# A change to a kernel

A Trainium2 kernel in Tile. Each change is traced through the code before it is run; then its result is given, and at the end why.

## The inputs

From the reference program:

~~~python
D_MODEL = 2048
BATCH = 1
SEQ = 256
DEPTH = 1
CHUNK = 64
N_MEM = 256
HG_WIDTH = D_MODEL // 2
HG_KDIM = 128
HG_HEADS = HG_WIDTH // HG_KDIM
HG_VDIM = HG_WIDTH // HG_HEADS
LRU_WIDTH = D_MODEL // 2
LRU_BLOCKS = 8
LRU_BLOCK = LRU_WIDTH // LRU_BLOCKS
CONV_WIDTH = 4
LRU_C = 8.0
XA_HEADS = 4
XA_HEAD_DIM = D_MODEL // XA_HEADS
D_FF = 256 * ((8 * D_MODEL // 3 + 255) // 256)
N_BRANCH = 2
IN_COLS = 4 * HG_WIDTH + 2 * LRU_WIDTH + N_BRANCH * D_MODEL
EPS = 1e-6
kernel_name = 'hybrid_hgrn2_rglru_gated_merge_macaron'
~~~

The reference program's inputs, by name, type and shape:

~~~text
x: float32 [1, 256, 2048]
mem: float32 [1, 256, 2048]
ffn1_norm: float32 [1, 2048]
ffn1_w_up: float32 [1, 2048, 11264]
ffn1_w_down: float32 [1, 5632, 2048]
mix_norm: float32 [1, 2048]
w_in: float32 [1, 2048, 10240]
b_gate: float32 [1, 2, 2048]
hgrn_lb_logits: float32 [2, 1024]
hgrn_norm: float32 [1, 1024]
conv_w: float32 [1, 4, 1024]
conv_b: float32 [1, 1024]
lru_wa: float32 [1, 8, 128, 128]
lru_ba: float32 [1, 1024]
lru_wx: float32 [1, 8, 128, 128]
lru_bx: float32 [1, 1024]
lru_lambda: float32 [1, 1024]
w_branch_a: float32 [1, 1024, 2048]
w_branch_b: float32 [1, 1024, 2048]
w_out: float32 [1, 2048, 2048]
xattn_norm: float32 [1, 2048]
mem_norm: float32 [1, 2048]
xattn_wq: float32 [1, 2048, 2048]
xattn_wkv: float32 [1, 2048, 4096]
xattn_wo: float32 [1, 2048, 2048]
ffn2_norm: float32 [1, 2048]
ffn2_w_up: float32 [1, 2048, 11264]
ffn2_w_down: float32 [1, 5632, 2048]
final_norm: float32 [2048]
~~~

## The kernel

This version passes the check below.

~~~python
from contextlib import ExitStack, contextmanager
from itertools import count
import concourse.bass as bass
import concourse.tile as tile
from concourse import mybir
from concourse._compat import with_exitstack
F32 = mybir.dt.float32
F32R = mybir.dt.float32r
ACT = mybir.ActivationFunctionType
ALU = mybir.AluOpType
P = 128
T = 256
D = 2048
KT = D // P
DFF = 5632
FT = DFF // P
NU = DFF // 256
NB = FT // 4
FAST = 13
EPS = 1e-6
HEADS = 4
HD = D // HEADS
LEVELS = [1, 2, 4, 8, 16, 32, 64]
BACC = {"dynamic_dma_scratch_size": 1024}
VEC = {}
_at = 0
for _name, _n in [
    ("ffn1_norm", 16), ("mix_norm", 16), ("xattn_norm", 16), ("mem_norm", 16),
    ("ffn2_norm", 16), ("final_norm", 16), ("hgrn_norm", 8), ("gate_a", 16),
    ("gate_b", 16), ("lb0", 8), ("lb1", 8), ("lam", 8), ("conv_w", 32),
    ("conv_b", 8), ("ba", 8), ("bx", 8),
    ("ident", P), ("masks", 64 * 5),
]:
    VEC[_name] = (_at, _n)
    _at += _n
NVEC = _at
def ffn_order(fast):
    left = {"fast": fast, "up": NU - fast}
    begun = {"fast": None, "up": None}
    out, ended, down = [], [], []
    names = count()
    blocks = seen = 0
    def step(kind):
        if begun[kind] is None:
            begun[kind] = [next(names), 0]
            left[kind] -= 1
        g, i = begun[kind]
        out.append((kind, g, i))
        begun[kind] = [g, i + 1]
        if i == 3:
            ended.append(g)
            begun[kind] = None
    total = 4 * (NU + NB)
    while len(out) < total:
        fasts = sum(e[0] == "fast" for e in out)
        more = left["fast"] or begun["fast"]
        if more and fasts * (total - 12) < 4 * fast * (len(out) - 3):
            step("fast")
            continue
        if not down and not begun["up"]:
            ready = seen // 2 - blocks
            if ready >= 2 or (ready and not left["up"] and not more):
                n = min(2, ready)
                down = [("down", blocks, n, c, b) for c in range(4) for b in range(blocks, blocks + n)]
                blocks += n
        seen = len(ended)
        if down:
            out.append(down.pop(0))
        elif left["up"] or begun["up"]:
            step("up")
        elif more:
            step("fast")
    number = {g: i for i, g in enumerate(ended)}
    return [(e[0], number[e[1]], e[2]) if e[0] != "down" else e for e in out]
@with_exitstack
def block_kernel(ctx: ExitStack, tc: tile.TileContext, xT, xin, memT, vec, gfin, lruw, wu1, wd1, win, wv,
                 wab, wout, wq, wk, wvm, wo, wu2, wd2, out_):
    nc = tc.nc
    pe, dve, act, sp = nc.tensor, nc.vector, nc.scalar, nc.sync
    def pool(name, bufs, **kw):
        return ctx.enter_context(tc.tile_pool(name=name, bufs=bufs, **kw))
    const = pool("const", 1)
    rawp = pool("raw", 3)
    slots = pool("slots", 26)
    small = pool("small", 2)
    psum = pool("psum", 8, space=bass.MemoryType.PSUM)
    scoped = {}
    @contextmanager
    def scope(**pools):
        with ExitStack() as inner:
            for name, bufs in pools.items():
                scoped[name] = inner.enter_context(tc.tile_pool(name=name, bufs=bufs, reuse_waits="tile"))
            yield
            scoped.clear()
    def slot(dt=F32, name="slot"):
        return slots.tile([P, 1024], dt, name=name, tag="slot")
    def t1(name="t1"):
        return scoped["tmp"].tile([P, T], F32, name=name, tag="t1")
    def bank(name="acc"):
        return psum.tile([P, 512], F32, name=name, tag="acc")
    vt = const.tile([P, NVEC], F32, name="vt")
    small_n = VEC["ident"][0]
    sp.dma_start(vt[:, :small_n], vec[:, :small_n])
    def col(name, i=0, n=1):
        a = VEC[name][0] + i
        return vt[:, a:a + n]
    ones = const.tile([P, P], F32, name="ones")
    dve.memset(ones, 1.0)
    eps = const.tile([P, 1], F32, name="eps")
    act.activation(eps, ones[:, :1], ACT.Copy, scale=EPS)
    xt = [const.tile([P, 4 * T], F32, name=f"x{q}") for q in range(4)]
    x = [xt[k // 4][:, (k % 4) * T:(k % 4 + 1) * T] for k in range(KT)]
    ident = col("ident", 0, P)
    def split(h, l, raw):
        act.activation(h, raw, ACT.Copy)
        dve.tensor_tensor(out=l, in0=raw, in1=h.bitcast(F32), op=ALU.subtract)
    def load(src, n):
        raw = rawp.tile([P, 2048], F32, name="raw", tag="raw")
        sp.dma_start(raw[:, :n], src)
        out = []
        for a in range(0, n, 1024):
            c = min(1024, n - a)
            h = scoped["wh"].tile([P, 1024], F32R, name="wh", tag="wh")
            l = scoped["wl"].tile([P, 1024], F32R, name="wl", tag="wl")
            split(h[:, :c], l[:, :c], raw[:, a:a + c])
            out.append((h, l))
        return out
    plan, ahead = [], []
    def plan_columns(name, w, which):
        plan.extend(((name, i), w[i], 2048) for i in which)
    def plan_rows(name, w, g):
        plan.extend(((name, g, kq), w[g, kq], 2048) for kq in range(4))
    for hf in range(2):
        for base in (8, 0):
            plan_columns("in", win, range(base + hf * 4, base + hf * 4 + 4))
        plan_rows("v", wv, hf)
        plan_columns("in", win, range(16 + hf * 4, 20 + hf * 4))
    for hf in range(2):
        for base in (24, 32):
            plan_columns("in", win, range(base + hf * 4, base + hf * 4 + 4))
    for m in range(KT):
        plan_columns("in", win, (40 + m, 56 + m))
    for name, w in (("ab", wab), ("out", wout), ("q", wq), ("k", wk)):
        plan_columns(name, w, range(KT))
    for g in range(4):
        plan_rows("mv", wvm, g)
    plan_columns("o", wo, range(KT))
    def weights(*key):
        while plan and len(ahead) < 2:
            k, src, n = plan.pop(0)
            ahead.append((k, load(src, n)))
        k, w = ahead.pop(0)
        assert k == key, (k, key)
        return w
    def wtile(w, k):
        h, l = w[k // 8]
        c = (k % 8) * P
        return h[:, c:c + P], l[:, c:c + P]
    def partial(acc, x, h, l, start, stop):
        pe.matmul(acc, h, x, start=start, stop=False)
        pe.matmul(acc[:, :T], l, x[:, :T], start=False, stop=stop)
    def product(xs, w, k0=0, n=None):
        n = len(xs) if n is None else n
        acc = bank()
        for k in range(n):
            h, l = wtile(w, k0 + k)
            partial(acc, xs[k], h, l, k == 0, k == n - 1)
        return acc
    def summed(acc, out=None, by=None):
        lo = t1("lo")
        act.activation(lo, acc[:, T:], ACT.Copy)
        out = t1("sum") if out is None else out
        dve.tensor_tensor(out=out, in0=acc[:, :T], in1=lo, op=ALU.add)
        if by is not None:
            dve.tensor_tensor(out=out, in0=out, in1=by, op=ALU.mult)
        return out
    class Operands:
        def __init__(self):
            self.tiles = []
            self.cur = None
        def new(self):
            if len(self.tiles) % 2 == 0:
                self.cur = slot(F32R, "ops")
            t = self.cur[:, (len(self.tiles) % 2) * 512:][:, :512]
            self.tiles.append(t)
            return t
        def add(self, src, gain=None):
            t = self.new()
            if gain is None:
                act.activation(t[:, :T], src, ACT.Copy)
                dve.tensor_tensor(out=t[:, T:], in0=src, in1=t[:, :T].bitcast(F32), op=ALU.subtract)
            else:
                act.activation(t[:, :T], src, ACT.Copy, scale=gain)
                dve.scalar_tensor_tensor(out=t[:, T:], in0=src, scalar=gain, in1=t[:, :T].bitcast(F32),
                                         op0=ALU.mult, op1=ALU.subtract)
            return t
    class Squares:
        def __init__(self):
            self.ss = None
        def add(self, src):
            if self.ss is None:
                self.ss = small.tile([P, T], F32, name="ss", tag="ss")
                act.activation(self.ss, src, ACT.Square)
            else:
                s = t1("sq")
                act.activation(s, src, ACT.Square)
                dve.tensor_tensor(out=self.ss, in0=self.ss, in1=s, op=ALU.add)
        def rstd(self):
            acc = bank()
            pe.matmul(acc[:, :T], ones, self.ss, start=True, stop=True)
            std = t1("std")
            act.activation(std, acc[:, :T], ACT.Sqrt, bias=eps, scale=1.0 / D)
            r = small.tile([P, T], F32, name="rstd", tag="rstd", bufs=3)
            dve.reciprocal(out=r, in_=std)
            return r
        def rstd_tokens(self):
            acc = bank()
            for t in range(2):
                pe.matmul(acc[:, t:t + 1], self.ss[:, t * P:(t + 1) * P], ones[:, :1], start=True, stop=True)
            std = small.tile([P, 2], F32, name="stdt", tag="stdt")
            act.activation(std, acc[:, :2], ACT.Sqrt, bias=eps, scale=1.0 / D)
            r = small.tile([P, 2], F32, name="rtok", tag="rtok")
            dve.reciprocal(out=r, in_=std)
            return r
    def residual(acc, m, by):
        for half in (acc[:, :T], acc[:, T:]):
            dve.scalar_tensor_tensor(out=x[m], in0=half, scalar=by, in1=x[m], op0=ALU.mult, op1=ALU.add)
    FFN_POOLS = dict(h=3, l=3, td=2, ev=1, hd=2, tmp=4)
    class TokenSquares:
        def __init__(self):
            self.ss = small.tile([P, 8], F32, name="sst", tag="sst")
        def add(self, c):
            for t in range(2):
                name = "hd" if "hd" in scoped else "tmp2"
                junk = scoped[name].tile([P, 512], F32, name="junk", tag=name)
                act.activation(junk, xt[c][:, t * 512:(t + 1) * 512], ACT.Square,
                               accum_out=self.ss[:, t * 4 + c:t * 4 + c + 1])
        def rstd_tokens(self):
            std = small.tile([P, 2], F32, name="stdt", tag="stdt")
            dve.tensor_reduce(out=std, in_=self.ss.rearrange("p (t c) -> p t c", t=2), axis=mybir.AxisListType.X,
                              op=ALU.add)
            act.activation(std, std, ACT.Sqrt, bias=eps, scale=1.0 / D)
            r = small.tile([P, 2], F32, name="rtok", tag="rtok")
            dve.reciprocal(out=r, in_=std)
            return r
    def by_feature(r):
        diag = t1("diag")
        for t in range(2):
            dve.tensor_scalar(out=diag[:, t * P:(t + 1) * P], in0=ident, scalar1=r[:, t:t + 1], scalar2=None,
                              op0=ALU.mult)
        acc = bank()
        pe.matmul(acc[:, :T], ones, diag, start=True, stop=True)
        o = small.tile([P, T], F32, name="rstd", tag="rstd", bufs=3)
        act.activation(o, acc[:, :T], ACT.Copy)
        return o
    def feature_major(c):
        accs = [bank(), bank()]
        for m in range(4):
            for t in range(2):
                pe.transpose(accs[m // 2][:, m % 2 * T + t * P:][:, :P], xt[c][:, t * 512 + m * P:][:, :P], ident)
        for i, acc in enumerate(accs):
            act.activation(xt[c][:, i * 512:(i + 1) * 512], acc, ACT.Copy)
    def token_major_x(c):
        accs = [bank(), bank()]
        for t in range(2):
            for m in range(4):
                pe.transpose(accs[t][:, m * P:(m + 1) * P], xt[c][:, m * T + t * P:][:, :P], ident)
        for t, acc in enumerate(accs):
            act.activation(xt[c][:, t * 512:(t + 1) * 512], acc, ACT.Copy)
    def operand_pairs(src, gain, q, xg):
        out = []
        for i in range(2):
            for z in range(2):
                k = 2 * i + z
                act.activation(xg[i][:, z * T:][:, :T], src[:, k * T:(k + 1) * T], ACT.Copy,
                               scale=col(gain, 4 * q + k))
            h = slot(F32R, "xh")
            l = slot(F32R, "xl") if FAST else h[:, 512:]
            split(h[:, :512], l[:, :512], xg[i][:, :512])
            out.append((h, l))
        def fast():
            for s, (h, l) in zip(xg, out):
                for o, a, b, op in ((4, 1, 3, ALU.add), (5, 4, 0, ALU.subtract), (6, 1, 0, ALU.subtract),
                                    (7, 2, 5, ALU.subtract)):
                    o, a, b = (s[:, j * P:(j + 1) * P] for j in (o, a, b))
                    dve.tensor_tensor(out=o, in0=a, in1=b, op=op)
                split(h[:, 512:], l[:, 512:], s[:, 512:])
        return out, fast if FAST else lambda: None
    def split_pool(name):
        return scoped[name].tile([P, 2048], F32R, name=name, tag=name)
    def prepare(e, wu, wd, cuts=1):
        raw = rawp.tile([P, 2048], F32, name="raw", tag="raw")
        src = wd[e[4], e[3]] if e[0] == "down" else wu[e[1], e[2]]
        if e[0] != "fast":
            h, l = split_pool("h"), split_pool("l")
            n = 2048 // cuts
            for a in range(0, 2048, n):
                sp.dma_start(raw[:, a:a + n], src[:, a:a + n])
                split(h[:, a:a + n], l[:, a:a + n], raw[:, a:a + n])
            return h, l
        sp.dma_start(raw, src)
        out = []
        for i in range(2):
            b = raw[:, i * 1024:(i + 1) * 1024]
            td = scoped["td"].tile([P, 1024], F32, name="td", tag="td")
            b12, b22, b21 = b[:, :T], b[:, 512:768], b[:, 768:]
            dve.tensor_tensor(out=td[:, :512].rearrange("p (i n) -> p i n", i=2),
                              in0=b12[:, None, :].broadcast_to([P, 2, T]),
                              in1=b[:, 256:768].rearrange("p (i n) -> p i n", i=2), op=ALU.subtract)
            dve.tensor_tensor(out=td[:, 512:768], in0=b22, in1=td[:, :T], op=ALU.subtract)
            dve.tensor_tensor(out=td[:, 768:], in0=b21, in1=td[:, 512:768], op=ALU.subtract)
            h, l = split_pool("h"), split_pool("l")
            split(h[:, :768], l[:, :768], b[:, 256:])
            split(h[:, 768:1792], l[:, 768:1792], td)
            out.append((h, l))
        return out
    def three(acc, a, b, ca, cb, n, start, stop):
        (ah, al), (bh, bl) = a, b
        ah, al = ah[:, ca:ca + P], al[:, ca:ca + P]
        bh, bl = bh[:, cb:cb + n], bl[:, cb:cb + n]
        first = pe.matmul(acc, ah, bh, start=start, stop=False)
        pe.matmul(acc, al, bh, start=False, stop=False)
        return first, pe.matmul(acc, ah, bl, start=False, stop=stop)
    SEVEN = [(2, 2, 0, 0), (5, 5, 0, 1), (6, 4, 3, 0), (0, 0, 2, 0), (4, 3, 2, 1), (7, 1, 1, 1), (3, 6, 1, 0)]
    in_order = mybir.DependencyInfo(mybir.DependencyClass.NoSync, mybir.DependencyReason.DATA)
    def ffn(order, wu, wd, pairs, sq, then, before=()):
        hids = {}
        accs = {}
        ahead = []
        todo = list(order)
        rstd = None
        def activate(g, gate, up):
            nonlocal rstd
            if rstd is None:
                rstd = sq.rstd_tokens()
            hid = scoped["hd"].tile([P, 512], F32, name="hid", tag="hd")
            for t in range(2):
                sg = t1("sg")
                act.activation(sg, gate[t], ACT.Silu, scale=rstd[:, t:t + 1])
                dve.scalar_tensor_tensor(out=hid[:, t * T:(t + 1) * T], in0=up[t], scalar=rstd[:, t:t + 1], in1=sg,
                                         op0=ALU.mult, op1=ALU.mult)
            acc = bank()
            for z in range(2):
                for t in range(2):
                    pe.transpose(acc[:, z * T + t * P:][:, :P], hid[:, t * T + z * P:][:, :P], ident)
            o = slot(F32R, "hidop")
            ov = o.rearrange("p (z s c) -> p z s c", z=2, s=2)
            av = acc.rearrange("p (z c) -> p z c", z=2)
            act.activation(ov[:, :, 0], av, ACT.Copy)
            dve.tensor_tensor(out=ov[:, :, 1], in0=av, in1=ov[:, :, 0].bitcast(F32), op=ALU.subtract)
            hids[g] = o
        for e in order:
            while todo and len(ahead) < 2:
                i = len(order) - len(todo)
                if i < len(before):
                    before[i]()
                ahead.append(prepare(todo.pop(0), wu, wd, 4 if before and i == 0 else 1))
            w = ahead.pop(0)
            kind = e[0]
            if kind == "fast":
                g, piece = e[1:]
                if piece == 0:
                    accs[g] = [bank() for _ in range(4)]
                bk = accs[g]
                for i in range(2):
                    p = 2 * piece + i
                    for j, (a, b, n, half) in enumerate(SEVEN):
                        begins = p == 0 and all(o[2] != n for o in SEVEN[:j])
                        ends = p == 7 and all(o[2] != n for o in SEVEN[j + 1:])
                        m = three(bk[n][:, half * T:(half + 1) * T], pairs[p], w[i], a * P, b * T, T, begins, ends)
                        if j:
                            tc.add_manual_dep(m[0].ins, last.ins.name, in_order, reason="same bank")
                        last = m[1]
                if piece == 3:
                    c = t1("c")
                    act.activation(c, bk[2][:, :T], ACT.Copy)
                    ev = scoped["ev"].tile([P, 1280], F32, name="ev", tag="ev")
                    two = lambda v: v.rearrange("p (i n) -> p i n", i=2)
                    dve.tensor_tensor(out=two(ev[:, :512]), in0=two(bk[0]), in1=c[:, None, :].broadcast_to([P, 2, T]),
                                      op=ALU.add)
                    dve.tensor_tensor(out=ev[:, 512:768], in0=bk[3][:, :T], in1=ev[:, 256:512], op=ALU.add)
                    dve.tensor_tensor(out=two(ev[:, 768:]), in0=bk[2][:, None, T:].broadcast_to([P, 2, T]),
                                      in1=two(ev[:, 256:768]), op=ALU.add)
                    dve.tensor_tensor(out=ev[:, 512:1024], in0=bk[1], in1=ev[:, 512:1024], op=ALU.add)
                    activate(g, (ev[:, :T], ev[:, 512:768]), (ev[:, 768:1024], ev[:, 1024:]))
            elif kind == "up":
                g, piece = e[1:]
                if piece == 0:
                    accs[g] = [bank(), bank()]
                for k in range(4):
                    a = pairs[2 * piece + k // 2]
                    for t in range(2):
                        three(accs[g][t], a, w, k % 2 * T + t * P, k * 512, 512, piece + k == 0, piece + k == 6)
                if piece == 3:
                    activate(g, [b[:, T:] for b in accs[g]], [b[:, :T] for b in accs[g]])
            else:
                first, n, c, block = e[1:]
                if block == first:
                    accs["down"] = [bank(), bank()]
                for k in range(4):
                    o = hids[2 * block + k // 2]
                    a = o[:, k % 2 * 512:][:, :512]
                    for t in range(2):
                        three(accs["down"][t], (a[:, :T], a[:, T:]), w, t * P, k * 512, 512,
                              block == first and k == 0, block == first + n - 1 and k == 3)
                if block == first + n - 1:
                    for t in range(2):
                        o = xt[c][:, t * 512:(t + 1) * 512]
                        dve.scalar_tensor_tensor(out=o, in0=accs["down"][t], scalar=0.5, in1=o, op0=ALU.mult,
                                                 op1=ALU.add)
                    if block == NB - 1:
                        then(c)
    pairs1, sq1 = [], TokenSquares()
    fast1 = []
    def head_x(q):
        src = scoped["td"].tile([P, 1024], F32, name="xf", tag="td")
        n = 256 if q == 0 else 1024
        for a in range(0, 1024, n):
            sp.dma_start(src[:, a:a + n], xT[:, q * 1024 + a:][:, :n])
        new, fast = operand_pairs(src, "ffn1_norm", q, [slot(name="xg") for _ in range(2)])
        pairs1.extend(new)
        fast1.append(fast)
    def head_rest():
        sp.dma_start(vt[:, small_n:], vec[:, small_n:])
        for c in range(4):
            for t in range(2):
                sp.dma_start(xt[c][:, t * 512:(t + 1) * 512], xin[t * P:(t + 1) * P, c * 512:(c + 1) * 512])
            sq1.add(c)
        for f in fast1:
            f()
    head = [lambda q=q: head_x(q) for q in range(4)] + [head_rest]
    par = const.tile([P, 96], F32, name="par")
    lb, oml, c8, nc8 = (par[:, i * 8:(i + 1) * 8] for i in range(4))
    w = [par[:, 32 + i * 8:40 + i * 8] for i in range(8)]
    def parameters():
        l0, l1, lam = col("lb0", 0, 8), col("lb1", 0, 8), col("lam", 0, 8)
        dve.tensor_tensor(out=w[0], in0=l0, in1=l1, op=ALU.max)
        dve.tensor_tensor(out=w[1], in0=l0, in1=w[0], op=ALU.subtract)
        dve.tensor_tensor(out=w[2], in0=l1, in1=w[0], op=ALU.subtract)
        act.activation(w[1], w[1], ACT.Exp)
        act.activation(w[2], w[2], ACT.Exp)
        dve.tensor_tensor(out=w[2], in0=w[1], in1=w[2], op=ALU.add)
        dve.reciprocal(out=w[2], in_=w[2])
        dve.tensor_tensor(out=lb, in0=w[1], in1=w[2], op=ALU.mult)
        dve.tensor_scalar(out=oml, in0=lb, scalar1=-1.0, scalar2=1.0, op0=ALU.mult, op1=ALU.add)
        act.activation(w[3], lam, ACT.Abs)
        act.activation(w[3], w[3], ACT.Exp, scale=-1.0)
        dve.tensor_scalar(out=w[4], in0=w[3], scalar1=2.0, scalar2=None, op0=ALU.add)
        dve.reciprocal(out=w[4], in_=w[4])
        dve.tensor_tensor(out=w[4], in0=w[3], in1=w[4], op=ALU.mult)
        dve.tensor_tensor(out=w[5], in0=w[4], in1=w[4], op=ALU.mult)
        dve.tensor_scalar(out=w[6], in0=w[5], scalar1=1.0 / 19, scalar2=None, op0=ALU.mult)
        for k in range(8, 0, -1):
            dve.scalar_tensor_tensor(out=w[6], in0=w[6], scalar=1.0 / (2 * k + 1), in1=w[5],
                                     op0=ALU.add, op1=ALU.mult)
        dve.scalar_tensor_tensor(out=w[6], in0=w[6], scalar=1.0, in1=w[4], op0=ALU.add, op1=ALU.mult)
        dve.tensor_scalar(out=w[7], in0=lam, scalar1=0.0, scalar2=None, op0=ALU.min)
        dve.scalar_tensor_tensor(out=w[7], in0=w[6], scalar=-2.0, in1=w[7], op0=ALU.mult, op1=ALU.add)
        dve.tensor_scalar(out=c8, in0=w[7], scalar1=8.0, scalar2=None, op0=ALU.mult)
        dve.tensor_scalar(out=nc8, in0=w[7], scalar1=-8.0, scalar2=None, op0=ALU.mult)
    xs2, sq2 = Operands(), TokenSquares()
    order1 = ffn_order(FAST)
    def to_mix(c):
        if c == 0:
            parameters()
        sq2.add(c)
        feature_major(c)
        for m in range(4 * c, 4 * c + 4):
            xs2.add(x[m], col("mix_norm", m))
    with scope(**FFN_POOLS):
        ffn(order1, wu1, wd1, pairs1, sq1, to_mix, head)
    middle = ExitStack()
    middle.enter_context(scope(wh=4, wl=4, tmp=10, tmp2=2, scores=1, extra=2))
    xs = xs2.tiles
    side = []
    def pump(n):
        while n > 0 and side:
            try:
                next(side[0])
                n -= 1
            except StopIteration:
                side.pop(0)
    def heads(t):
        return t.rearrange("p (h t) -> p h t", h=4)
    Q, F, G, XB, GB = ({} for _ in range(5))
    v = [scoped["extra"].tile([P, 1024], F32, name=f"v{t}", tag="extra") for t in range(2)]
    rs = {}
    def proj(i):
        acc = product(xs, weights("in", i))
        if not rs:
            rs["t"] = sq2.rstd_tokens()
            rs["f"] = by_feature(rs["t"])
        return acc
    def unit_silu(to, base, i):
        hf, h = divmod(i, 4)
        if h == 0:
            to[hf] = slot(name="silu")
        s = summed(proj(base + i), by=rs["f"])
        o = heads(to[hf])[:, h]
        act.activation(o, s, ACT.Sigmoid)
        dve.tensor_tensor(out=o, in0=o, in1=s, op=ALU.mult)
    def unit_f(i):
        hf, h = divmod(i, 4)
        if h == 0:
            F[hf] = slot(name="f")
        s = summed(proj(8 + i), by=rs["f"])
        o = heads(F[hf])[:, h]
        act.activation(s, s, ACT.Sigmoid)
        dve.tensor_scalar(out=o, in0=s, scalar1=oml[:, i:i + 1], scalar2=lb[:, i:i + 1], op0=ALU.mult, op1=ALU.add)
    def unit_plain(to, base, i):
        hf, h = divmod(i, 4)
        if h == 0:
            to[hf] = slot(name="plain")
        summed(proj(base + i), out=heads(to[hf])[:, h], by=rs["f"])
    vacc = {}
    def token_major(w_of, xs, g, kq, accs):
        w = weights(*w_of)
        for j in range(4):
            k = kq * 4 + j
            h, l = (t[:, (j % 2) * 512:][:, :512] for t in w[j // 2])
            for t in range(2):
                a, b = t * P, T + t * P
                pe.matmul(accs[t], xs[k][:, a:a + P], h, start=(k == 0), stop=False)
                pe.matmul(accs[t], xs[k][:, a:a + P], l, start=False, stop=False)
                pe.matmul(accs[t], xs[k][:, b:b + P], h, start=False, stop=(k == KT - 1))
    def unit_v(g, kq):
        if kq == 0:
            vacc[g] = [bank(), bank()]
        token_major(("v", g, kq), xs, g, kq, vacc[g])
        if kq == 3:
            for t in range(2):
                act.activation(v[t][:, g * 512:(g + 1) * 512], vacc[g][t], ACT.Copy, scale=rs["t"][:, t:t + 1])
    gates = {}
    def unit_gate(m, which):
        if m % 4 == 0:
            gates[which, m // 4] = slot(name="gate")
        g = heads(gates[which, m // 4])
        summed(proj(40 + 16 * which + m), out=g[:, m % 4], by=rs["f"])
        if m % 4 == 3:
            for i in range(4):
                act.activation(g[:, i], g[:, i], ACT.Sigmoid, bias=col("gate_b" if which else "gate_a", m - 3 + i))
    Y = {}
    def hgrn(hf):
        q, f = Q[hf], F[hf]
        kk = slot(name="k")
        dve.tensor_scalar(out=kk, in0=f, scalar1=-1.0, scalar2=1.0, op0=ALU.mult, op1=ALU.add)
        yield
        S = scoped["scores"].tile([P, 3 * 512], F32, name="S", tag="S")
        Sv = S.rearrange("p (g h t) -> p g h t", g=3, h=4)
        qv, kv = heads(q), heads(kk)
        for g in range(2):
            acc = bank()
            for h in range(4):
                pe.matmul(acc[:, h * P:(h + 1) * P], kv[:, h, g * P:(g + 1) * P], qv[:, h, g * P:(g + 1) * P],
                          start=True, stop=True)
            dve.tensor_tensor(out=Sv[:, g], in0=acc.rearrange("p (h t) -> p h t", h=4),
                              in1=ident[:, None, :].broadcast_to([P, 4, P]), op=ALU.mult)
            yield
        dve.tensor_tensor(out=q, in0=q, in1=f, op=ALU.mult)
        yield
        tots = slot(name="tots")
        tot, at = f, 0
        for li, n in enumerate(LEVELS):
            acc = bank()
            if n >= 32:
                for g in range(2):
                    for h in range(4):
                        i = g * 4 + h
                        for a in range(0, P, 2 * n):
                            s = g * P + a
                            pe.matmul(acc[a:a + n, i * n:(i + 1) * n], kv[:, h, s:s + n], qv[:, h, s + n:s + 2 * n],
                                      start=True, stop=True)
                for a in range(0, P, 2 * n):
                    act.activation(S[a:a + n, :1024].rearrange("p (i t) -> p i t", t=P)[:, :, a + n:a + 2 * n],
                                   acc[a:a + n, :8 * n].rearrange("p (i n) -> p i n", n=n), ACT.Copy)
                yield
            for g in range(2 if n < 32 else 0):
                for h in range(4):
                    i = g * 4 + h
                    r = qv[:, h, g * P:(g + 1) * P].rearrange("p (j two n) -> p j two n", two=2, n=n)[:, :, 1]
                    pe.matmul(acc[:, i * 64:(i + 1) * 64], kv[:, h, g * P:(g + 1) * P], r, start=True, stop=True)
            if n < 32:
                part = scoped["tmp2"].tile([P, 512], F32, name="part", tag="part")
                dve.tensor_tensor(out=part.rearrange("p (i t) -> p i t", i=8),
                                  in0=acc.rearrange("p (i t) -> p i t", i=8),
                                  in1=col("masks", li * 64, 64)[:, None, :].broadcast_to([P, 8, 64]), op=ALU.mult)
                yield
                to = S[:, :1024].rearrange("p (i two n) -> p i two n", two=2, n=n)[:, :, 1]
                dve.tensor_tensor(out=to, in0=to, in1=part.rearrange("p (i n) -> p i n", n=n), op=ALU.add)
                yield
            pairs = tot.rearrange("p (j two) -> p j two", two=2)
            for t, side_of, by in ((q, 1, 0), (kk, 0, 1)):
                o = t.rearrange("p (j two n) -> p j two n", two=2, n=n)[:, :, side_of]
                dve.tensor_tensor(out=o, in0=o, in1=pairs[:, :, by:by + 1].broadcast_to([P, 512 // n, n]), op=ALU.mult)
                yield
            if n < 64:
                new = tots[:, at:at + 512 // n]
                at += 512 // n
                dve.tensor_tensor(out=new, in0=pairs[:, :, 0], in1=pairs[:, :, 1], op=ALU.mult)
                tot = new
        acc = bank()
        for h in range(4):
            pe.matmul(acc[:, h * P:(h + 1) * P], kv[:, h, :P], qv[:, h, P:], start=True, stop=True)
        act.activation(S[:, 1024:], acc, ACT.Copy)
        yield
        y = Y["a", hf] = slot(name="ya")
        for pair in range(2):
            os, squares = [], []
            for z in range(2):
                h = pair * 2 + z
                c = (hf * 4 + h) * P
                o = bank()
                pe.matmul(o[:, :T], v[0][:, c:c + P], Sv[:, ::2, h, :], start=True, stop=False)
                pe.matmul(o[:, P:T], v[1][:, c:c + P], Sv[:, 1, h, :], start=False, stop=True)
                os.append(o)
                s = t1("osq")
                act.activation(s, o[:, :T], ACT.Square)
                squares.append(s)
            yield
            ss = bank()
            for z in range(2):
                pe.matmul(ss[:, z * T:(z + 1) * T], ones, squares[z], start=True, stop=True)
            std = scoped["tmp2"].tile([P, 512], F32, name="ostd", tag="part")
            act.activation(std, ss, ACT.Sqrt, bias=eps, scale=1.0 / P)
            yield
            for z in range(2):
                h = pair * 2 + z
                o = heads(y)[:, h]
                r = std[:, z * T:(z + 1) * T]
                dve.reciprocal(out=r, in_=r)
                dve.tensor_tensor(out=o, in0=os[z][:, :T], in1=r, op=ALU.mult)
                dve.scalar_tensor_tensor(out=o, in0=o, scalar=col("hgrn_norm", hf * 4 + h), in1=heads(G[hf])[:, h],
                                         op0=ALU.mult, op1=ALU.mult)
                yield
    def lru(hf):
        xb = heads(XB[hf])
        xc, r, i, a = slot(name="xc"), slot(name="r"), slot(name="i"), slot(name="a")
        lw = slot(name="lw")
        sp.dma_start(lw, lruw[:, hf * 1024:(hf + 1) * 1024])
        for n in range(4):
            b = hf * 4 + n
            o = heads(xc)[:, n]
            act.activation(o, xb[:, n], ACT.Identity, bias=col("conv_b", b), scale=col("conv_w", b))
            for j in range(1, 4):
                dve.scalar_tensor_tensor(out=o[:, j:], in0=xb[:, n, :T - j], scalar=col("conv_w", j * 8 + b),
                                         in1=o[:, j:], op0=ALU.mult, op1=ALU.add)
                if j % 2:
                    yield
            for to, wi, bias in ((r, 0, "ba"), (i, 4, "bx")):
                acc = bank()
                pe.matmul(acc[:, :T], lw[:, (wi + n) * P:(wi + n + 1) * P], o, start=True, stop=True)
                act.activation(heads(to)[:, n], acc[:, :T], ACT.Sigmoid, bias=col(bias, b))
        for n in range(4):
            b = hf * 4 + n
            act.activation(heads(a)[:, n], heads(r)[:, n], ACT.Exp, scale=c8[:, b:b + 1])
            act.activation(heads(r)[:, n], heads(r)[:, n], ACT.Tanh, scale=nc8[:, b:b + 1])
        m = slot(name="m")
        act.activation(m, a, ACT.Square)
        dve.scalar_tensor_tensor(out=m, in0=m, scalar=1.0, in1=r, op0=ALU.add, op1=ALU.mult)
        yield
        act.activation(m, m, ACT.Sqrt)
        dve.memset(heads(m)[:, :, 0:1], 1.0)
        dve.memset(heads(a)[:, :, 0:1], 0.0)
        dve.tensor_tensor(out=xc, in0=xc, in1=i, op=ALU.mult)
        yield
        dve.tensor_tensor(out=xc, in0=xc, in1=m, op=ALU.mult)
        yield
        dve.tensor_tensor_scan(out=r, data0=a, data1=xc, initial=0.0, op0=ALU.mult, op1=ALU.add)
        yield
        yield
        y = Y["b", hf] = slot(name="yb")
        act.activation(GB[hf], GB[hf], ACT.Gelu_apprx_tanh)
        dve.tensor_tensor(out=y, in0=r, in1=GB[hf], op=ALU.mult)
        yield
    units = []
    for hf in range(2):
        units += [lambda i=i: unit_f(i) for i in range(hf * 4, hf * 4 + 4)]
        units += [lambda i=i: unit_silu(Q, 0, i) for i in range(hf * 4, hf * 4 + 4)]
        units += [lambda hf=hf, kq=kq: unit_v(hf, kq) for kq in range(4)]
        units += [lambda i=i: unit_silu(G, 16, i) for i in range(hf * 4, hf * 4 + 4)]
        units += [lambda hf=hf: side.append(hgrn(hf))]
    for hf in range(2):
        units += [lambda i=i: unit_plain(XB, 24, i) for i in range(hf * 4, hf * 4 + 4)]
        units += [lambda i=i: unit_plain(GB, 32, i) for i in range(hf * 4, hf * 4 + 4)]
        units += [lambda hf=hf: side.append(lru(hf))]
    for m in range(KT):
        units += [lambda m=m: unit_gate(m, 0), lambda m=m: unit_gate(m, 1)]
    for u in units:
        u()
        pump(2)
    pump(1 << 30)
    ys = Operands()
    for which in "ab":
        for h in range(8):
            ys.add(heads(Y[which, h // 4])[:, h % 4])
    merged = Operands()
    for m in range(KT):
        w_m = weights("ab", m)
        parts = [product(ys.tiles[8 * b:8 * b + 8], w_m, 8 * b, 8) for b in range(2)]
        a = summed(parts[0], by=heads(gates[0, m // 4])[:, m % 4])
        b = summed(parts[1], by=heads(gates[1, m // 4])[:, m % 4])
        dve.tensor_tensor(out=a, in0=a, in1=b, op=ALU.add)
        merged.add(a)
    xs3, sq3 = Operands(), Squares()
    for m in range(KT):
        residual(product(merged.tiles, weights("out", m)), m, 1.0)
        xs3.add(x[m], col("xattn_norm", m))
        sq3.add(x[m])
    qs = Operands()
    ms, sqm = Operands(), Squares()
    for m in range(KT):
        acc = product(xs3.tiles, weights("q", m))
        if m == 0:
            rstd = sq3.rstd()
            dve.tensor_scalar(out=rstd, in0=rstd, scalar1=HD ** -0.5, scalar2=None, op0=ALU.mult)
        qs.add(summed(acc, by=rstd))
        if m % 4 == 0:
            mt = slot(name="mem")
            sp.dma_start(mt, memT[:, m * T:(m + 4) * T])
        mk = heads(mt)[:, m % 4]
        ms.add(mk, col("mem_norm", m))
        sqm.add(mk)
    ks = Operands()
    for m in range(KT):
        acc = product(ms.tiles, weights("k", m))
        if m == 0:
            rmem, rmtok = sqm.rstd(), sqm.rstd_tokens()
        ks.add(summed(acc, by=rmem))
    probs = {}
    def scores(h):
        p = slot(name="p")
        pv = p.rearrange("p (t m) -> p t m", t=4)
        for t in range(2):
            acc = bank()
            for j in range(4):
                d = h * 4 + j
                a, b = t * P, T + t * P
                pe.matmul(acc, qs.tiles[d][:, a:a + P], ks.tiles[d], start=(j == 0), stop=False)
                pe.matmul(acc[:, :T], qs.tiles[d][:, b:b + P], ks.tiles[d][:, :T], start=False, stop=(j == 3))
            s = summed(acc, out=pv[:, t])
            st = small.tile([P, 4], F32, name="st", tag="st", bufs=4)
            dve.tensor_reduce(out=st[:, 0:1], in_=s, axis=mybir.AxisListType.X, op=ALU.max)
            dve.tensor_scalar(out=st[:, 1:2], in0=st[:, 0:1], scalar1=-1.0, scalar2=None, op0=ALU.mult)
            act.activation(s, s, ACT.Exp, bias=st[:, 1:2], accum_out=st[:, 2:3])
            dve.reciprocal(out=st[:, 3:4], in_=st[:, 2:3])
            dve.tensor_scalar(out=s, in0=s, scalar1=st[:, 3:4], scalar2=None, op0=ALU.mult)
            yield
        acc = bank()
        for mt in range(2):
            for t in range(2):
                pe.transpose(acc[:, mt * T + t * P:][:, :P], pv[:, t, mt * P:(mt + 1) * P], ident)
        ps = slot(F32R, "ps")
        psv = ps.rearrange("p (m t) -> p m t", m=2)
        av = acc.rearrange("p (m t) -> p m t", m=2)
        act.activation(psv[:, :, :T], av, ACT.Copy)
        dve.tensor_tensor(out=psv[:, :, T:], in0=av, in1=psv[:, :, :T].bitcast(F32), op=ALU.subtract)
        probs[h] = ps
        yield
    side += [scores(h) for h in range(HEADS)]
    vs = {}
    for g in range(4):
        accs = [bank(), bank()]
        for kq in range(4):
            token_major(("mv", g, kq), ms.tiles, g, kq, accs)
            pump(1)
        for t in range(2):
            s = slot(F32R, "vs")
            f = scoped["tmp2"].tile([P, 512], F32, name="vf", tag="part")
            act.activation(f, accs[t], ACT.Copy, scale=rmtok[:, t:t + 1])
            act.activation(s[:, :512], f, ACT.Copy)
            dve.tensor_tensor(out=s[:, 512:], in0=f, in1=s[:, :512].bitcast(F32), op=ALU.subtract)
            vs[g, t] = s
    pump(1 << 30)
    os = Operands()
    for h in range(HEADS):
        for j in range(4):
            acc = bank()
            for t in range(2):
                ps = probs[h][:, t * 512:(t + 1) * 512]
                s = vs[h, t]
                pe.matmul(acc, s[:, j * P:(j + 1) * P], ps, start=(t == 0), stop=False)
                pe.matmul(acc[:, :T], s[:, 512 + j * P:512 + (j + 1) * P], ps[:, :T], start=False, stop=(t == 1))
            os.add(summed(acc))
    pairs2, sq4 = [], TokenSquares()
    for m in range(KT):
        residual(product(os.tiles, weights("o", m)), m, 1.0)
        if m % 4 == 3:
            q = m // 4
            both = rawp.tile([P, 2048], F32, name="xg", tag="raw")
            new, fast = operand_pairs(xt[q], "ffn2_norm", q, (both[:, :1024], both[:, 1024:]))
            pairs2 += new
            fast()
            token_major_x(q)
            sq4.add(q)
    middle.close()
    sq5 = TokenSquares()
    gains = []
    def to_out(c):
        if c % 2 == 0:
            gains.append(slot(name="gfin"))
            sp.dma_start(gains[-1], gfin[:, c * 512:c * 512 + 1024])
        g = gains[c // 2][:, c % 2 * 512:][:, :512]
        sq5.add(c)
        for t in range(2):
            o = xt[c][:, t * 512:(t + 1) * 512]
            dve.tensor_tensor(out=o, in0=o, in1=g, op=ALU.mult)
        if c == 2:
            root = small.tile([P, 1], F32, name="root", tag="root")
            act.activation(root, xt[c][:, :1], ACT.Abs)
            act.activation(root, root, ACT.Sqrt)
    with scope(**FFN_POOLS):
        ffn(ffn_order(FAST), wu2, wd2, pairs2, sq4, to_out)
        r = sq5.rstd_tokens()
        for c in range(4):
            for t in range(2):
                o = xt[c][:, t * 512:(t + 1) * 512]
                if c == 3 or (c == 2 and t):
                    act.activation(o, o, ACT.Copy, scale=r[:, t:t + 1])
                else:
                    dve.tensor_scalar(out=o, in0=o, scalar1=r[:, t:t + 1], scalar2=None, op0=ALU.mult)
                sp.dma_start(out_[t * P:(t + 1) * P, c * 512:(c + 1) * 512], o)
def _layout(inputs):
    import numpy as np
    a = {k: np.asarray(v) for k, v in inputs.items()}
    def columns(w):
        k, m = w.shape
        return np.ascontiguousarray(w.reshape(k // P, P, m // P, P).transpose(2, 1, 0, 3)).reshape(m // P, P, k)
    def rows(w):
        m = w.shape[1]
        w = w.reshape(4, 4, P, m // 512, 512).transpose(3, 0, 2, 1, 4)
        return np.ascontiguousarray(w).reshape(m // 512, 4, P, 2048)
    def up(w):
        w = w.reshape(4, 4, P, 2, NU, 256)[:, :, :, ::-1]
        return np.ascontiguousarray(w.transpose(4, 0, 2, 1, 3, 5)).reshape(NU, 4, P, 2048)
    def down(w):
        w = w.reshape(NB, 4, P, 4, 512)
        return np.ascontiguousarray(w.transpose(0, 3, 2, 1, 4)).reshape(NB, 4, P, 2048)
    def features(t):
        return np.ascontiguousarray(t[0].T.reshape(KT, P, T).transpose(1, 0, 2)).reshape(P, KT * T)
    def vector(t):
        return t.reshape(-1, P).T
    vec = np.zeros((P, NVEC), np.float32)
    def put(name, t):
        at, n = VEC[name]
        vec[:, at:at + n] = t
    for name in ("ffn1_norm", "mix_norm", "xattn_norm", "mem_norm", "ffn2_norm", "hgrn_norm", "conv_w", "conv_b"):
        put(name, vector(a[name][0]))
    put("final_norm", vector(a["final_norm"]))
    put("gate_a", vector(a["b_gate"][0, 0]))
    put("gate_b", vector(a["b_gate"][0, 1]))
    put("lb0", vector(a["hgrn_lb_logits"][0]))
    put("lb1", vector(a["hgrn_lb_logits"][1]))
    put("ba", vector(a["lru_ba"][0]))
    put("bx", vector(a["lru_bx"][0]))
    put("lam", vector(a["lru_lambda"][0]))
    put("ident", np.eye(P, dtype=np.float32))
    s, t = np.arange(P)[:, None], np.arange(64)[None, :]
    put("masks", np.concatenate([(s // n == 2 * (t // n)) for n in LEVELS[:5]], axis=1).astype(np.float32))
    w = a["w_in"][0]
    win = columns(np.concatenate([w[:, :2048], w[:, 3072:]], axis=1))
    lruw = np.stack([a["lru_wa"][0].reshape(2, 4, P, P), a["lru_wx"][0].reshape(2, 4, P, P)], axis=1)
    lruw = lruw.transpose(3, 0, 1, 2, 4)
    wab = columns(np.concatenate([a["w_branch_a"][0], a["w_branch_b"][0]]))
    wkv = a["xattn_wkv"][0]
    return {
        "xT": features(a["x"]), "xin": np.ascontiguousarray(a["x"][0]), "memT": features(a["mem"]), "vec": vec,
        "gfin": np.ascontiguousarray(np.broadcast_to(a["final_norm"], (P, D))),
        "lruw": np.ascontiguousarray(lruw).reshape(P, 16 * P),
        "wu1": up(a["ffn1_w_up"][0]), "wd1": down(a["ffn1_w_down"][0]),
        "win": win, "wv": rows(w[:, 2048:3072]), "wab": wab, "wout": columns(a["w_out"][0]),
        "wq": columns(a["xattn_wq"][0]), "wk": columns(wkv[:, :D]), "wvm": rows(wkv[:, D:]),
        "wo": columns(a["xattn_wo"][0]),
        "wu2": up(a["ffn2_w_up"][0]), "wd2": down(a["ffn2_w_down"][0]),
    }
def kernel(**inputs):
    import numpy as np
    import concourse.bacc as bacc
    from concourse.bass_utils import run_bass_kernel_spmd
    arrays = _layout(inputs)
    nc = bacc.Bacc("TRN2", target_bir_lowering=False, num_devices=1, **BACC)
    args = [
        nc.dram_tensor(n, t.shape, mybir.dt.from_np(t.dtype), kind="ExternalInput").ap() for n, t in arrays.items()
    ]
    args.append(nc.dram_tensor("out", (T, D), F32, kind="ExternalOutput").ap())
    with tile.TileContext(nc) as tc:
        block_kernel(tc, *args)
    r = run_bass_kernel_spmd(nc, [arrays], core_ids=[0])
    return unlayout(np.asarray(r.results[0]["out"]))
def unlayout(o):
    return o.reshape(1, T, D)
~~~

## The check

Each version is built for the chip and then run in the instruction-level simulator with its race detector on. The run must end, and the outputs must be finite and agree with the reference within bounds. A version can fail by a data race, a semaphore race, a deadlock, NaN or inf, wrong values, a read of memory that it has not written, or a refusal by the build. The simulator fills memory that was never written with NaN and refuses most reads of bytes that still belong to an earlier tile. Tile gives a tile its slot at its first write; tiles of one tag take their slots in the order in which the code first writes them, while other ready work may be reordered; a deadlock over slots is found when the kernel is built.

## Change 1, to the kernel above

~~~diff
--- before.py
+++ after.py
@@ -16,7 +16,7 @@
 FT = DFF // P
 NU = DFF // 256
 NB = FT // 4
-FAST = 13
+FAST = 0
 EPS = 1e-6
 HEADS = 4
 HD = D // HEADS
@@ -81,7 +81,7 @@
         return ctx.enter_context(tc.tile_pool(name=name, bufs=bufs, **kw))
     const = pool("const", 1)
     rawp = pool("raw", 3)
-    slots = pool("slots", 26)
+    slots = pool("slots", 20)
     small = pool("small", 2)
     psum = pool("psum", 8, space=bass.MemoryType.PSUM)
     scoped = {}
@@ -225,7 +225,7 @@
     def residual(acc, m, by):
         for half in (acc[:, :T], acc[:, T:]):
             dve.scalar_tensor_tensor(out=x[m], in0=half, scalar=by, in1=x[m], op0=ALU.mult, op1=ALU.add)
-    FFN_POOLS = dict(h=3, l=3, td=2, ev=1, hd=2, tmp=4)
+    FFN_POOLS = dict(h=5, l=5, td=1, hd=2, tmp=3)
     class TokenSquares:
         def __init__(self):
             self.ss = small.tile([P, 8], F32, name="sst", tag="sst")
@@ -296,7 +296,12 @@
             n = 2048 // cuts
             for a in range(0, 2048, n):
                 sp.dma_start(raw[:, a:a + n], src[:, a:a + n])
-                split(h[:, a:a + n], l[:, a:a + n], raw[:, a:a + n])
+                if cuts > 1:
+                    split(h[:, a:a + n], l[:, a:a + n], raw[:, a:a + n])
+            if cuts == 1:
+                act.activation(h, raw, ACT.Copy)
+                act.activation(l, h.bitcast(F32), ACT.Copy, scale=-1.0)
+                nc.gpsimd.dma_start(l, raw, accum_op=ALU.add)
             return h, l
         sp.dma_start(raw, src)
         out = []
@@ -350,7 +355,7 @@
             dve.tensor_tensor(out=ov[:, :, 1], in0=av, in1=ov[:, :, 0].bitcast(F32), op=ALU.subtract)
             hids[g] = o
         for e in order:
-            while todo and len(ahead) < 2:
+            while todo and len(ahead) < 3:
                 i = len(order) - len(todo)
                 if i < len(before):
                     before[i]()
@@ -470,7 +475,7 @@
     with scope(**FFN_POOLS):
         ffn(order1, wu1, wd1, pairs1, sq1, to_mix, head)
     middle = ExitStack()
-    middle.enter_context(scope(wh=4, wl=4, tmp=10, tmp2=2, scores=1, extra=2))
+    middle.enter_context(scope(wh=4, wl=4, tmp=8, tmp2=2, scores=1, extra=9))
     xs = xs2.tiles
     side = []
     def pump(n):
@@ -483,7 +488,7 @@
     def heads(t):
         return t.rearrange("p (h t) -> p h t", h=4)
     Q, F, G, XB, GB = ({} for _ in range(5))
-    v = [scoped["extra"].tile([P, 1024], F32, name=f"v{t}", tag="extra") for t in range(2)]
+    v = [slot(name=f"v{t}") for t in range(2)]
     rs = {}
     def proj(i):
         acc = product(xs, weights("in", i))
@@ -533,7 +538,7 @@
     gates = {}
     def unit_gate(m, which):
         if m % 4 == 0:
-            gates[which, m // 4] = slot(name="gate")
+            gates[which, m // 4] = scoped["extra"].tile([P, 1024], F32, name="gate", tag="extra")
         g = heads(gates[which, m // 4])
         summed(proj(40 + 16 * which + m), out=g[:, m % 4], by=rs["f"])
         if m % 4 == 3:
~~~

### Trace

1. The diff in order.
   - `FAST = 0`: `ffn_order`, `operand_pairs`, and the "fast" branches of `prepare` and `ffn`.
   - `pool("slots", 20)`: tag "slot", [P,1024] of 4 bytes, 26 buffers become 20.
   - `FFN_POOLS`: h and l 3→5, td 2→1, ev dropped, tmp 4→3.
   - `prepare`: with `cuts == 1`, h and l come from two activations and a gpsimd accumulating DMA into l.
   - `len(ahead) < 3`: one more FFN weight prefetched.
   - middle scope: tmp 10→8, extra 2→9.
   - `v` moves from "extra" to "slot"; the eight gate tiles move from "slot" to "extra".

2. `ffn_order(0)`: `left["up"]` is 22 and `more` is `None`, so `step("fast")` is never called. `total` is 4*(22+11) = 132. Five groups have ended when the first down list starts (`seen` lags by one), and that list consumes four of them. No "fast" entry exists, so nothing reads `scoped["ev"]`.

3. `operand_pairs` now takes `l = h[:, 512:]`, so a pair is one slot and FFN 1 holds 8. `three` reads at most column 384+128 = 512 of each half, inside what `split` wrote. FFN 1 peaks near 8 pairs plus 5 or 6 hidden tiles; in the last down pass the pairs are dead and `xs2` takes 8. That stays under 20.

4. Is the accumulating DMA legal? It is issued from gpsimd, and the Trainium skill on DMA gives accumulation and casts (a float32r destination among them) to the software path only. It reads l after the second activation has written all 2048 columns. Both accesses go through tiles, so Tile orders them, and the matmul on l waits for the DMA. The value is raw − h, as before.

5. Prefetch depth: three ahead plus the one in use need four of five h and l buffers. At the first entry `before[0..2]` run, which supply pairs 0 to 5, and piece 0 needs 0 and 1. `head_x(3)` is traced at the second entry and `head_rest` at the third, before `activate` at piece 3 reads `ident` and `sq1`. The single td buffer only serialises the four xf loads.

6. Space: FFN scope was 48+8+5+4+4 = 69 KiB and becomes 80+4+4+3 = 91 KiB, +22. Slots fall by 24 KiB. The net is 2 KiB less than the passing kernel. The middle scope is 16+16+8+8+6+36 = 90 KiB, below the FFN scope.

7. Slots in the branch phase. At the first write of GB1: xs 8, v 2, Q1, G1, ya0, XB0, GB0, XB1, kk1, tots1 and GB1 make 19. In `lru(0)`, after `hgrn(1)` has ended: xs 8, ya 2, XB and GB 4, plus xc, r, i, a, lw make 19. `m` comes after lw and XB0 are read. Gates take 8 of 9 extra buffers. This part fits.

8. ab and out: `ys` 8 + `merged` 8, then `merged` 8 + `xs3` 8. Both are 16.

9. The q loop: xs3 8, qs and ms growing one slot each per two trips, mt 1. At m = 10 qs makes 8+6+5+1 = 20, and the sixth ms slot would be the 21st. Does this lock? The products for m = 11..15 need weights and PSUM banks only; five banks of eight suffice even without evacuation. Once they have run, xs3 gives back 8 slots, so the q loop can get through with reordering.

10. The k loop: qs 8 + ms 8 = 16 are live. `ks.add` takes a slot on even m, so the fifth, at m = 8, finds 20 in use. What can release one?
   - ms is read by all k products and then by `token_major(("mv", g, kq), ms.tiles, ...)` up to g = 3.
   - qs and ks are read by the `scores` matmuls.

11. The most favourable reordering: k products 8..15 run. Their sums fill most of the eight t1 buffers, and what remains waits in a bank or so. Then mv g = 0 takes two banks, and `scores(0)` takes one each for t = 0 and t = 1. Those matmuls read only `qs.tiles[0..3]` and `ks.tiles[0..3]`, already written, and need no slot. When they finish, two qs and two ks slots come free. The four remaining ks slots can then be written.

12. Count after that: qs 6 + ks 6 + ms 8 = 20. The next tile of the tag is `p = slot(name="p")` of `scores(0)`, first written by `summed(acc, out=pv[:, t])`. It is the 21st. All eight ks slots must be written before it, because first writes of a tag keep code order.

13. Can anything still release a slot for p? `scores(0)` next does `acc = bank()` and transposes `pv`, so that bank's first write needs p. In the code's order of the "acc" tag, the banks of `scores(1)` and of mv g = 1..3 come after this transpose bank. They cannot be written before it, even if banks are free. So the matmuls that would release ms, or the remaining qs and ks, wait for the transposes; the transposes wait for p; p waits for one of those slots. mv g = 0 alone releases no ms tile, since every g reads all 16. The cycle closes.

14. The old count: 8+8+8 = 24 of 26, which left room for p and ps while heads released qs and ks two by two. Moving gates out and v in does not help here, since both are dead by the attention phase.

15. Remaining places: `vs`, `os` and FFN 2 come after the stuck point and cannot relieve it. FFN 2 uses the same `prepare` with `cuts == 1` throughout.

16. Weighing: the new operands look legal, the space total is smaller, and no unordered access was found. The slot shortage in attention holds even under the most favourable reordering, and a slot cycle is found while the kernel is built. The forecast is a deadlock over "slot" at `p` in `scores(0)`, or already at the ks tiles if the scheduler does not reach that far ahead.

Verdict before the run: it deadlocks (chance of passing: 5 in 100).

### Result

The version deadlocked.

~~~text
DeadlockException: Deadlock detected!
Tile p_12739 (needed by I-12751, InstTensorTensor from kernel.py::173) is waiting for a slot of tag 'slot' of pool 'slots' (bufs=20); all of that tag's slots are held by ops_11032, ops_11143, ops_11252, ops_11257, ops_11366, ops_11369, ops_11478, ops_11483, ops_11592, ops_11595, ops_11704, ops_11709, ops_11818, ops_11821, ops_12145, ops_12246, ops_12347, ops_12448, ops_12549, ops_12650.
Tile wh_12971 (needed by I-12973, InstActivation from kernel.py::115) is waiting for a slot of tag 'wh' (without tag= or offset=, a tile's tag is its name) of pool 'wh' (bufs=4); all of that tag's slots are held by wh_12854, wh_12858, wh_12919, wh_12923.
Tile raw_13128 (needed by I-13129, InstDMACopy from kernel.py::119) is waiting for a slot of tag 'raw' (without tag= or offset=, a tile's tag is its name) of pool 'raw' (bufs=3); all of that tag's slots are held by raw_12969, raw_13011, raw_13064.
If the tiles on a line above must be live at the same time, raise bufs= for their tag or give some of them another tag.
  line 890, in kernel: with tile.TileContext(nc) as tc:
~~~

## Trying a fix

Steps 10 to 13 hold: the message's p_12739 is the p of `scores(0)`, and its 20 "slot" holders are 20 ops tiles, matching step 12's qs 6, ms 8 and ks 6. `pool("slots", 20)` set it off. A repair must house qs elsewhere; the gates' "extra" buffers are dead by then.

~~~diff
--- before.py
+++ after.py
@@ -179,7 +179,8 @@
             self.tiles = []
             self.cur = None
+            self.fresh = lambda: slot(F32R, "ops")
         def new(self):
             if len(self.tiles) % 2 == 0:
-                self.cur = slot(F32R, "ops")
+                self.cur = self.fresh()
             t = self.cur[:, (len(self.tiles) % 2) * 512:][:, :512]
             self.tiles.append(t)
@@ -713,4 +714,5 @@
         sq3.add(x[m])
     qs = Operands()
+    qs.fresh = lambda: scoped["extra"].tile([P, 1024], F32R, name="qs", tag="extra")
     ms, sqm = Operands(), Squares()
     for m in range(KT):
~~~

The eight qs tiles fit the nine "extra" buffers once gates are read, and no space is added. Slots then peak at 17 in the q loop (xs3 8, ms 8, mt 1) and 16 in the k loop. In attention ms 8, the remaining ks, p, ps and vs stay at 20 or below. `os` and FFN 2 need fewer. The risk left is the accumulating DMA into float32r; the tight SBUF total is unchanged; passing is more likely than not. Chance of passing: 76 in 100.

The patched version passed the check.

The pass bears out that eight `qs` tiles in "extra" end the cycle, at 20 slots; the patched version was not run on a chip. The patch cures the fault and gives up no line of the change. "A repair must house qs elsewhere" is too strong: moving `ks` would also leave `ms` 8 and `qs` 8 in slots. That choice would keep the q loop's shortage, which this patch also mends.

## Why change 1 failed

The deciding rule is that tiles of one tag take their slots at first write, in code order, and it holds for two tags at once here: "slot" and "acc". It comes from the check's description; the link through the banks is read from the code. Before the change, `pool("slots", 26)` protected these lines, because p still found a free slot while all 24 operand tiles were live.

On a chip. The build stops while the instructions are being ordered, so no program exists and nothing reaches a chip.

The trace in hindsight. The forecast was right, and steps 10 to 13 decided it.

The failing run settles the doubt of step 9, since the q loop got through its shortage at 20 slots. It also settles the alternative in step 16, `already at the ks tiles`: all eight `ks` slots were granted before the stop at p. Step 11's favourable reordering is borne out by the two released `qs` and two released `ks` tiles.

The patched version kept the accumulating DMA, the deeper prefetch, the 20 slots and the new pools, and passed. So the run agrees with steps 4 to 6 on legality and space, and showed no second fault.

To carry over. When a change cuts the buffers of a tag shared across phases, count that tag's live tiles in every phase, including phases the change does not touch. Then check whether the reads that would free a slot depend, through the first-write order of another tag such as the PSUM banks, on the tile that is waiting.
